# A change to a kernel

A Trainium2 kernel in Tile. Each change is traced through the code before it is run; then its result is given, and at the end why.

## The inputs

From the reference program:

~~~python
D_MODEL = 2048
BATCH = 1
SEQ = 256
DEPTH = 1
N_MIXERS = 3
PLE_DIM = 256
NORM_EPS = 1e-6
NEG_INF = -1e30
TINY = 1e-30
Q_BLOCK = 128
N_BUCKETS = 32
BUCKET_MAX_DIST = 2048
N_BIAS_HEADS = 16
LRU_WIDTH = D_MODEL
LRU_BLOCKS = 8
LRU_BLOCK_W = LRU_WIDTH // LRU_BLOCKS
CONV_W = 4
LRU_C = 8.0
DIL_PATTERNS = ((128, 1), (512, 4), (2048, 16))
N_DIL = len(DIL_PATTERNS)
DIL_HEADS = 16
DIL_HEAD_DIM = 64
DIL_WIDTH = DIL_HEADS * DIL_HEAD_DIM
DIL_IN_COLS = N_DIL * 3 * DIL_WIDTH + DIL_WIDTH
NSA_HEADS = 16
NSA_KV_GROUPS = 4
NSA_REP = NSA_HEADS // NSA_KV_GROUPS
NSA_HEAD_DIM = 128
NSA_WIDTH = NSA_HEADS * NSA_HEAD_DIM
NSA_KV_WIDTH = NSA_KV_GROUPS * NSA_HEAD_DIM
CMP_BLOCK = 32
CMP_STRIDE = 16
CMP_HIDDEN = 512
SEL_BLOCK = 64
SEL_TOPK = 16
WIN = 512
SEL_QCHUNK = 16
FORCE_BONUS = 1e4
NSA_SPLITS = (NSA_WIDTH,) + (NSA_KV_WIDTH,) * 6 + (3 * NSA_HEADS, NSA_WIDTH)
NSA_IN_COLS = sum(NSA_SPLITS)
N_BRANCHES = 3
POOL_WINDOWS = (2, 4, 8, 16)
N_POOL_GROUPS = 4
def setup_inputs(seed=0):
    out = dict(first_inputs(seed))
    for name, value in second_inputs(seed + 1).items():
        if name != "x":
            out[name + "_2"] = value
    return out
def setup_inputs(seed=0):
    import zlib
    import numpy as np
    out = dict(_drawn_inputs(seed))
    spreads = {}
    factors = {'a_b_r': 32.078, 'a_b_i': 8.0, 'pool_scale_2': 3.157, 'rel_bias_2': 2.752}
    for name, (base, spread) in spreads.items():
        noise = np.random.default_rng([zlib.crc32(name.encode()), seed]).standard_normal(out[name].shape)
        drawn = base * np.exp(spread * noise) if base else spread * noise
        out[name] = jnp.asarray(drawn.astype(out[name].dtype))
    for name, factor in factors.items():
        out[name] = (out[name] * factor).astype(out[name].dtype)
    return out
~~~

## The kernel

This version passes the check below. Parts that the changes do not touch are left out, as marked.

~~~python
import math
from contextlib import ExitStack
import numpy as np
import concourse.bass as bass
import concourse.tile as tile
from concourse import mybir
from concourse._compat import with_exitstack
F32 = mybir.dt.float32
F32R = mybir.dt.float32r
AF = mybir.ActivationFunctionType
ALU = mybir.AluOpType
AX = mybir.AxisListType
P = 128
T = 256
D = 2048
KT = D // P
EPS = 1e-6
NHEAD = 8
TOPK = 64
FLT_MASKED = -3.0e38
FLT_TAKEN = -3.4e38
NEG = -1.0e30
_VEC = {}
_NV = 0
for _n, _w in (("g_pre", 16), ("g_post", 16), ("cw", 64), ("cb", 16), ("br", 16), ("bi", 16),
               ("lam", 16), ("g0", 16), ("g1", 16), ("g2", 16), ("g3", 16), ("ps", 8),
               ("cw2", 24)):
# ... lines 28 to 34 stand in the diff
        self.chunks = chunks
        self.raw_bufs, self.hl_bufs = raw_bufs, hl_bufs
        self.pieces = [(c, p) for c, (_, n) in enumerate(chunks) for p in range(n)]
        self.raw, self.hl = {}, {}
        self.loaded = self.hi_done = self.lo_done = self.used = 0
    def load(self, parts=1, after_first=None):
        if self.loaded >= len(self.chunks):
            return
        ap, _ = self.chunks[self.loaded]
        t = self.pool.tile([P, 2048], F32, tag="wraw", bufs=self.raw_bufs, name=f"wraw{self.loaded}")
        w = ap.shape[1] // parts
        for i in range(parts):
            self.nc.sync.dma_start(t[:, i * w:(i + 1) * w], ap[:, i * w:(i + 1) * w])
            if after_first and i == 0:
                after_first()
        self.raw[self.loaded] = t
        self.loaded += 1
    def piece(self, i):
        c, p = self.pieces[i]
        ap, n = self.chunks[c]
        w = ap.shape[1] // n
        return c, p == n - 1, w, self.raw[c][:, p * w:(p + 1) * w]
    def split_hi(self):
        i = self.hi_done
        if i >= len(self.pieces):
            return 0.0
        _, _, w, src = self.piece(i)
        hi = self.pool.tile([P, 1024], F32R, tag="whi", bufs=self.hl_bufs, name=f"whi{i}")
        lo = self.pool.tile([P, 1024], F32R, tag="wlo", bufs=self.hl_bufs, name=f"wlo{i}")
        self.hl[i] = (hi[:, :w], lo[:, :w])
        self.nc.scalar.activation(hi[:, :w], src, AF.Copy)
        self.hi_done += 1
        return w / 1024
    def split_lo(self):
        i = self.lo_done
        if i >= self.hi_done:
            return 0.0
        c, last, w, src = self.piece(i)
        hi, lo = self.hl[i]
        self.nc.vector.tensor_tensor(lo, src, hi.bitcast(F32), op=ALU.subtract)
        self.lo_done += 1
        if last:
            del self.raw[c]
            self.load()
        return w / 1024
    def split(self):
        self.split_hi()
        self.split_lo()
    def split_first(self, parts):
        _, _, w, src = self.piece(0)
        hi = self.pool.tile([P, 1024], F32R, tag="whi", bufs=self.hl_bufs, name="whi0")
        lo = self.pool.tile([P, 1024], F32R, tag="wlo", bufs=self.hl_bufs, name="wlo0")
        self.hl[0] = (hi, lo)
        for i in range(parts):
            c = slice(i * w // parts, (i + 1) * w // parts)
            self.nc.scalar.activation(hi[:, c], src[:, c], AF.Copy)
            self.nc.vector.tensor_tensor(lo[:, c], src[:, c], hi[:, c].bitcast(F32), op=ALU.subtract)
        self.hi_done = self.lo_done = 1
    def take(self):
        while self.lo_done <= self.used:
            self.split_lo()
        hl = self.hl.pop(self.used)
        self.used += 1
        return hl
class Task:
    __slots__ = ("eng", "cost", "fn", "deps", "done", "take", "free")
    def __init__(self, eng, cost, fn, deps, take, free):
        self.eng, self.cost, self.fn, self.done = eng, cost, fn, None
        self.deps = [x for x in deps if x is not None]
        self.take, self.free = take or {}, free or {}
class Sched:
    LAG = {"PE": 3}
    def __init__(self, bufs):
        self.q, self.now = [], 0
        self.room = {"ACT": 0.0, "DVE": 0.0, "POOL": 0.0, "PE": 0.0}
        self.left = dict(bufs)
    def add(self, eng, cost, fn, *deps, take=None, free=None):
        t = Task(eng, cost, fn, deps, take, free)
        self.q.append(t)
        return t
# ... lines 115 to 156 left out
def tile_kernel(ctx: ExitStack, tc: tile.TileContext, d):
# ... lines 158 to 191 left out
    def add(name, lo=0, hi=None, pieces=2):
        for i in range(lo, d[name].shape[0] if hi is None else hi):
            chunks.append((d[name][i], pieces))
# ... lines 195 to 223 left out
    for q in range(4):
        add("up", 16 * q, 16 * q + 16)
# ... lines 226 to 230 left out
    X = sb.tile([P, KT, T], F32, name="X")
# ... lines 232 to 238 left out
    nc.sync.dma_start(X[:, 12:16, :], d["xT"][:, 12:16, :])
    nc.sync.dma_start(cst, d["cst"])
    pool_fix = cst[:, 0:4 * _POOL_FIX]
    ident = cst[:, 4 * _POOL_FIX:4 * _POOL_FIX + P]
    tri = cst[:, 4 * _POOL_FIX + P:4 * _POOL_FIX + 2 * P]
    def V(name, j, n=1):
        c = _VEC[name] + j
        return vec[:, c:c + n]
    one = sb.tile([P, 1], F32, name="one")
    pool.memset(one, 1.0)
    eps = sb.tile([P, 1], F32, name="eps")
    pool.memset(eps, EPS)
    def table(fn):
        act.activation(small(1, "tbl"), one, fn)
    table(AF.Sqrt)
    zero = sb.tile([P, 2 * T], mybir.dt.bfloat16, name="zero")
    dve.memset(zero, 0.0)
    def warm(n):
        b = bank()
        for _ in range(n):
            pe.matmul(b, zero[:, :P], zero, start=True, stop=True)
        S.free(ps=1)
    warm(9)
    class Group:
        def __init__(self, n):
            self.n = n
            S.make_room(ps=(n + 1) // 2)
            self.banks = [bank() for _ in range((n + 1) // 2)]
            self.begun = set()
        def ps(self, m):
            return self.banks[m // 2][:, m % 2, :]
        def mm(self, m, lhsT, rhs, stop):
            b = m // 2
            pe.matmul(self.ps(m), lhsT, rhs, start=b not in self.begun, stop=stop,
                      skip_group_check=True)
            self.begun.add(b)
        def mac(self, m, wh, wl, xh, xl, stop=False):
            self.mm(m, wh, xh, False)
            self.mm(m, wh, xl, False)
            self.mm(m, wl, xh, stop)
    class Wide:
        def __init__(self, n):
            self.n = n
            S.make_room(ps=n)
            self.banks = [bank() for _ in range(n)]
            self.begun = set()
        def mac(self, m, wh, wl, xhl, stop=False):
            pe.matmul(self.banks[m], wh, xhl, start=m not in self.begun, stop=False, skip_group_check=True)
            pe.matmul(self.banks[m][:, 0, :], wl, xhl[:, 0, :], start=False, stop=stop, skip_group_check=True)
            self.begun.add(m)
        def merged(self, box, name, *deps):
            def right():
                box[name] = t4(n=f"m{name}")
                for m in range(self.n):
                    act.activation(box[name][:, m, :], self.banks[m][:, 1, :], AF.Copy)
            def left():
                for m in range(self.n):
                    dve.tensor_tensor(box[name][:, m, :], box[name][:, m, :], self.banks[m][:, 0, :], op=ALU.add)
            return Dv(1.4, left, A(1.5, right, *deps, take=T4[1]), free=PS[self.n])
    class Tok:
        def __init__(self):
            S.make_room(ps=2)
            self.n = 4
            self.banks = [bank() for _ in range(2)]
            self.begun = set()
        def ps(self, t):
            return self.banks[t].rearrange("p a b -> p (a b)")
        def mac(self, t, wh, wl, xh, xl, stop=False):
            ts = slice(t * P, (t + 1) * P)
            o = self.ps(t)
            pe.matmul(o, xh[:, ts], wh, start=t not in self.begun, stop=False)
            pe.matmul(o, xh[:, ts], wl, start=False, stop=False)
            pe.matmul(o, xl[:, ts], wh, start=False, stop=stop)
            self.begun.add(t)
    def half(ap, t):
        return ap.rearrange("p a b -> p (a b)")[:, t * 512:(t + 1) * 512]
    def spread_row(row, lo, w):
        return bass.AP(tensor=row.tensor, offset=row.offset + lo, ap=[[0, P], [1, w]])
    def pumped(tiles):
        l = ws.split_lo()
# ... lines 319 to 325 stand in the diff
            hi, lo = ws.take()
            for a in range(per):
                kt = kts[p * per + a]
                x = rhs(kt)
                if isinstance(grp, Tok):
                    c = slice(a * 512, (a + 1) * 512)
                    for t in range(2):
                        grp.mac(t, hi[:, c], lo[:, c], *x[:2], kt == last_kt)
                    continue
                if isinstance(grp, Wide):
                    x = (x[2],)
# ... lines 337 to 350 stand in the diff
        S.flush()
        hl = [ws.take(), ws.take()]
        for b in range(2):
            for a in range(4):
                hi, lo = hl[a // 2]
                xh, xl = rhs(n - 4 + a)[:2]
                for m in (2 * b, 2 * b + 1):
                    c = (a % 2 * grp.n + m) * P
                    grp.mac(m, hi[:, c:c + P], lo[:, c:c + P], xh, xl, a == 3)
            evac(b)
    def rhs_of(h, ready=None):
        def get(k):
            if ready is not None:
                S.need(ready[k // 4])
            return h[:, 0, k, :], h[:, 1, k, :], h[:, :, k, :]
        return get
    def hl16(n):
        return sb.tile([P, 2, KT, T], F32R, tag="B32", bufs=2, name=n)
    def bc(ap, n):
        return ap[:, None, :].to_broadcast([P, n, T])
    def q4(h, n):
        return h[:, 0, 4 * n:4 * n + 4, :], h[:, 1, 4 * n:4 * n + 4, :]
    def hi_of(h, x):
        act.activation(h, x, AF.Copy)
    def lo_of(l, x, h):
        dve.tensor_tensor(l, x, h.bitcast(F32), op=ALU.subtract)
    def split_tasks(get, *deps, free=None):
        a = A(0.95, lambda: hi_of(get()[0], get()[2]), *deps)
        return Dv(1.13, lambda: lo_of(get()[1], get()[2], get()[0]), a, free=free)
    def hi_scaled(h, k, src, gname):
        act.activation(h[:, 0, k, :], src, AF.Copy, scale=V(gname, k))
    def lo_scaled(h, k, src, gname):
        dve.scalar_tensor_tensor(h[:, 1, k, :], src, V(gname, k), h[:, 0, k, :].bitcast(F32),
                                 op0=ALU.mult, op1=ALU.subtract)
    def scaled_tasks(h, k0, src, gname, *deps):
        def hi():
            for i in range(4):
                hi_scaled(h, k0 + i, src[:, i, :], gname)
        def lo():
            for i in range(4):
                lo_scaled(h, k0 + i, src[:, i, :], gname)
        return Dv(1.6, lo, A(1.6, hi, *deps))
    def scale_banks(dst, grp, r):
        for b in range(2):
            dve.tensor_tensor(dst[:, 2 * b:2 * b + 2, :], grp.banks[b], bc(r, 2), op=ALU.mult)
    class Norm:
        def __init__(self):
            self.acc = sb.tile([P, T], F32, tag="nacc", bufs=1, name=nm("nacc"))
            self.last = None
            self.n = 0
        def fold(self, sq):
            dve.tensor_tensor(sq[:, 0:2, :], sq[:, 0:2, :], sq[:, 2:4, :], op=ALU.add)
            if self.n == 0:
                dve.tensor_tensor(self.acc, sq[:, 0, :], sq[:, 1, :], op=ALU.add)
            else:
                dve.tensor_tensor(sq[:, 0, :], sq[:, 0, :], sq[:, 1, :], op=ALU.add)
                dve.tensor_tensor(self.acc, self.acc, sq[:, 0, :], op=ALU.add)
            self.n += 1
        def fold2(self, sq):
            dve.tensor_tensor(sq[:, 0, :], sq[:, 0, :], sq[:, 1, :], op=ALU.add)
            dve.tensor_tensor(self.acc, self.acc, sq[:, 0, :], op=ALU.add)
        def tasks(self, srcs, *deps):
            box = []
            def sq():
                box.append(t4(n="sq"))
                w = 4 // len(srcs)
                for i, s in enumerate(srcs):
                    act.activation(box[0][:, w * i:w * i + w, :], s, AF.Square)
            a = A(1.0, sq, *deps, take=T4[1])
            self.last = Dv(1.3, lambda: self.fold(box[0]), a, self.last, free=T4[1])
            return a
        def rstd(self, extra=(), wait=True, fill=(), idle=(0, 0)):
            box = {}
            def sums(ts, first, last):
                for i, s in enumerate(ts):
                    for b in range(2):
                        pe.matmul(box["bk"][:, 0, b:b + 1], s[:, b * P:(b + 1) * P], one,
                                  start=first and i == 0 and b == 0, stop=last and i == len(ts) - 1,
                                  skip_group_check=True)
            def total():
# ... lines 431 to 435 left out
            def root():
                box["w"] = small(2, "w")
                act.activation(box["w"], box["ps"], AF.Sqrt, scale=1.0 / D, bias=eps)
            def newton():
                v, w = small(2, "v"), box["w"]
                self.c = small(2, "c")
                dve.tensor_scalar(v, box["ps"], 1.0 / D, EPS, op0=ALU.mult, op1=ALU.add)
# ... lines 443 to 559 left out
    def ri(m):
# ... lines 561 to 571 left out
        for b in range(2):
            grp = Group(4)
            linear(grp, (0, 1), lambda k: (xb["h"][:, 2 * b + k, :], xb["l"][:, 2 * b + k, :]), 1, 1)
            sigs.append(A(1.8, lambda b=b, grp=grp: sig(b, grp), *sigs, take=T4[2 - 2 * b], free=PS[2]))
        S.free(T4=2)
# ... lines 577 to 611 left out
    for m in range(4):
        grp = Group(4)
        if m == 0:
            grp_g = Group(4)
            for c in range(4):
                linear(grp, range(4 * c, 4 * c + 4), rhsU, 2, KT - 1, ahead if c in (1, 2) else None)
                linear(grp_g, range(4 * c, 4 * c + 4), rhsU, 2, KT - 1)
# ... lines 619 to 623 left out
        full(grp, rhsU)
# ... lines 625 to 627 left out
        grp = Group(4)
        full(grp, rhsU)
# ... lines 630 to 644 left out
        grp = Group(4)
# ... lines 646 to 658 left out
        S.free(T4=1)
# ... lines 660 to 665 left out
        S.free(T4=1)
    grps = []
    for n in range(3):
        grps.append(Group(4))
        for c in range(3):
            linear(grps[n], range(4 * c, 4 * c + 4), rhsY, 2, KT - 1)
    for n, g in enumerate(grps):
        linear(g, range(12, 16), rhsY, 2, KT - 1)
# ... lines 674 to 681 left out
    def proj(n, half=None):
        if n not in pgrp:
            pgrp[n] = (Group(4), ws.take())
        grp, (hi, lo) = pgrp[n]
        for k in (0, 1) if half is None else (half,):
            for m in range(4):
                c = (4 * k + m) * P
                grp.mac(m, hi[:, c:c + P], lo[:, c:c + P], ph[:, k, :], pl[:, k, :], k == 1)
# ... lines 690 to 693 left out
        S.free(ps=2)
# ... lines 695 to 713 left out
    S.free(ps=2)
# ... lines 715 to 721 left out
    S.free(T2=2)
# ... lines 723 to 745 left out
    for n in range(4):
        g = Wide(4)
        full(g, rhsH)
# ... lines 749 to 773 left out
    def att_group(i0, n):
        g = Group(n)
        full(g, rhsG)
# ... lines 777 to 789 left out
    for c in range(4):
        for p in range(2):
            hi, lo = ws.take()
            for a in range(2):
                k = 4 * c + 2 * p + a
                wh, wl = hi[:, a * 272:(a + 1) * 272], lo[:, a * 272:(a + 1) * 272]
                for b in range(2):
# ... lines 797 to 799 left out
                    pe.matmul(vb[b], xl, wh, start=False, stop=k == KT - 1)
# ... lines 801 to 837 left out
        return Dv(0.65, acc, r, prev, free=dict(T2=1))
# ... lines 839 to 960 left out
    def pool_done(grp, n):
# ... lines 962 to 983 left out
        def hi():
# ... lines 985 to 988 left out
        d_ready[n] = Dv(1.13, lambda: lo_of(dhl[n][1], box["u"], dhl[n][0]), A(0.95, hi, *ws_, take=T4[2]),
                        free=T4[3])
    for n in range(2):
        g = Group(4)
        full(g, rhsG)
        pool_done(g, n)
    ys_ready = {}
    def pool_w():
        for p in range(2):
            hi, lo = ws.take()
# ... lines 999 to 1001 left out
            for a in range(2):
                g = 2 * p + a
                grp = Group(2)
                for k in range(2):
                    kk = 2 * a + k
                    for m in range(2):
                        c = ((a * 2 + k) * 2 + m) * P
                        grp.mac(m, hi[:, c:c + P], lo[:, c:c + P], dh[:, kk, :], dl[:, kk, :], k == 1)
# ... lines 1010 to 1021 left out
    def conv_done(m, grp):
# ... lines 1023 to 1040 left out
        def hi():
            hi_of(YS[:, 0, 8 + m, :], box["y"])
        def lo():
# ... lines 1044 to 1047 left out
        ys_ready.setdefault(2 + m // 4, []).append(Dv(0.35, lo, A(0.4, hi, y), free=dict(T1=1)))
    a_ready = {}
    for m in range(8):
        g = Group(3)
        full(g, rhsG)
# ... lines 1053 to 1066 left out
    M, m_ready = [None], {}
    def gate_done(n, g, gg):
        box = {}
        def load():
            box["b"] = t2(n="bg").rearrange("p a b -> p (a b)")
            nc.scalar.dma_start(box["b"], spread_row(d["bg"], n * D + g * 512, 512))
# ... lines 1073 to 1095 left out
    def turn_mix(g):
# ... lines 1097 to 1106 left out
        def hi():
            for b in range(2):
                hi_of(dst(0, b), box[b])
        def lo():
            for b in range(2):
                lo_of(dst(1, b), box[b], dst(0, b))
        m_ready[g] = Dv(1.4, lo, A(1.2, hi, Pe(1.0, tr, acc_t[g], take=PS[2], free=T4[1])), free=PS[2])
    for n in range(3):
# ... lines 1115 to 1117 left out
        for g in range(4):
            gg = Tok()
            full(gg, rhsG)
            box = gate_done(n, g, gg)
            gb = Tok()
            full(gb, rb, 8)
            branch_done(n, g, box, gb)
    S.free(T4=4)
# ... lines 1126 to 1139 left out
    for n in range(4):
# ... lines 1141 to 1145 left out
        full(g, rhsM)
# ... lines 1147 to 1149 left out
    def up(n, what):
        for i in range(4):
            (hi_scaled if what == "hi" else lo_scaled)(N, 4 * n + i, X[:, 4 * n + i, :], "g2")
    for b in range(2):
        hs, xs = slice(2 * b, 2 * b + 2), X[:, 2 * b:2 * b + 2, :]
        dve.tensor_tensor(yg[0][:, hs, :], yg[0][:, hs, :], bc(n3.pr, 2), op=ALU.mult)
        dve.tensor_tensor(xs, xs, yg[0][:, hs, :], op=ALU.add)
        for i in range(2 * b, 2 * b + 2):
            hi_scaled(N, i, X[:, i, :], "g2")
        if b == 0:
            S.need(r_copy)
        for i in range(2 * b, 2 * b + 2):
            lo_scaled(N, i, X[:, i, :], "g2")
    S.free(T4=1)
    pumped(8)
    res_mul(1, n3.r)
    res_add(1)
    up(1, "hi")
    scaled_copy(3, g, "g1")
    S.free(ps=2)
    res_mul(2, n3.r)
    up(1, "lo")
    res_add(2)
    def late(n, *deps):
        return Dv(1.6, lambda: up(n, "lo"), A(1.6, lambda: up(n, "hi"), *deps))
    n_ready = {0: None, 1: None, 2: late(2)}
    n_ready[3] = late(3, Dv(2.3, lambda: (res_mul(3, n3.r), res_add(3))))
    for n in range(4):
        norm.tasks([X[:, 4 * n:4 * n + 4, :]], n_ready[3])
    rhsN = rhs_of(N, n_ready)
    r4_done, n4 = [None], norm
    dacc, dacc_t = {}, {}
    ssq = [sb.tile([P, 4], F32, name=f"ssq{t}") for t in range(2)]
    gains, gains_ready = [], []
    def up_done(n, g, HD, ready):
        box = {}
        def rel():
            dve.scalar_tensor_tensor(box["t"], box["t"], 0.0, bc(n4.r, 4), op0=ALU.max, op1=ALU.mult)
        def sqr():
            act.activation(box["t"], box["t"], AF.Square)
        ready[n] = split_tasks(lambda: (*q4(HD, n), box["t"]), A(0.95, sqr, Dv(1.2, rel, r4_done[0], g.merged(box, "t"))),
                               free=T4[1])
    def x_half(n, t):
        return half(X[:, 4 * n:4 * n + 4, :], t)
    def turn(n):
        box = []
        def tr():
            for t in range(2):
                box.append(bank())
                o = box[t].rearrange("p a b -> p (a b)")
                for k in range(4):
                    pe.transpose(o[:, k * P:(k + 1) * P], X[:, 4 * n + k, t * P:(t + 1) * P], ident)
        def back():
            for t in range(2):
                act.activation(x_half(n, t), box[t].rearrange("p a b -> p (a b)"), AF.Copy)
        return A(1.2, back, Pe(1.0, tr, r4_done[0], n_ready[3], take=PS[2]), free=PS[2])
    def load_gains():
        for i in range(2):
            gains.append(sb.tile([P, 4, T], F32, tag="T4", bufs=T4_BUFS, name=f"g3_{i}"))
            nc.sync.dma_start(gains[i].rearrange("p a b -> p (a b)"), spread_row(d["g3"], i * 1024, 1024))
    def square(n, t):
        act.activation(sqd, half(dacc[n], t), AF.Square, accum_out=ssq[t][:, n:n + 1])
    def gain(n, t):
        dve.tensor_tensor(half(dacc[n], t), half(dacc[n], t), half(gains[n // 2], n % 2), op=ALU.mult)
    def down_done(q, n, g):
        def first():
            dacc[n] = t4(n="dacc")
            for t in range(2):
                act.activation(half(dacc[n], t), g.ps(t), AF.Copy)
        def more():
            for t in range(2):
                dve.tensor_tensor(half(dacc[n], t), half(dacc[n], t), g.ps(t), op=ALU.add)
        if q == 0:
            dacc_t[n] = A(1.2, first, take=T4[1], free=PS[2])
            return
        dacc_t[n] = Dv(1.3, more, dacc_t[n], free=PS[2])
        if q == 3:
            t = A(1.4, lambda: [square(n, t) for t in range(2)], dacc_t[n])
            Dv(1.3, lambda: [gain(n, t) for t in range(2)], t, gains_ready[0])
    sqd = sb.tile([P, 512], F32, tag="nacc", bufs=1, name="sqd")
    for q in range(4):
        HD = hl16(f"HD{q}")
# ... lines 1232 to 1238 stand in the diff
            up_done(n, g, HD, ready)
        if q == 0:
            for n in range(4):
                turn(n)
        if q == 2:
            gains_ready.append(A(0.1, load_gains, take=T4[2]))
        rh = rhs_of(HD, ready)
        for n in range(4):
            if q == 3 and n == 3:
                break
            g = Tok()
            full(g, rh)
            down_done(q, n, g)
    A(1.28, lambda: table(AF.Sqrt))
    g = Tok()
    for c in range(3):
        linear(g, range(4 * c, 4 * c + 4), rh, 2, KT - 1)
    S.flush()
    hl = [ws.take(), ws.take()]
    def finish(t):
        o = half(dacc[3], t)
        dve.tensor_tensor(o, o, g.ps(t), op=ALU.add)
        square(3, t)
        gain(3, t)
        s, w, v, r = small(1, "s"), small(1, "w"), small(1, "v"), small(1, "r")
        dve.reduce_sum(s, ssq[t], axis=AX.X)
        act.activation(w, s, AF.Sqrt, scale=1.0 / D, bias=eps)
        dve.tensor_scalar(v, s, 1.0 / D, EPS, op0=ALU.mult, op1=ALU.add)
        dve.reciprocal(w, w)
        dve.scalar_tensor_tensor(v, v, -0.5, w, op0=ALU.mult, op1=ALU.mult)
        dve.tensor_tensor(v, v, w, op=ALU.mult)
        dve.scalar_tensor_tensor(r, v, 1.5, w, op0=ALU.add, op1=ALU.mult)
        for n in range(4):
            xs = x_half(n, t)
            dve.scalar_tensor_tensor(xs, half(dacc[n], t), r, xs, op0=ALU.mult, op1=ALU.add)
            eng = nc.sync if n % 2 else nc.scalar
            eng.dma_start(d["out"][t * P:(t + 1) * P, n * 512:(n + 1) * 512], xs)
    for t in range(2):
        for a in range(4):
            hi, lo = hl[a // 2]
            c = slice(a % 2 * 512, (a % 2 + 1) * 512)
            g.mac(t, hi[:, c], lo[:, c], *rh(KT - 4 + a)[:2], a == 3)
        finish(t)
def _kchunks(w, groups, kper=4):
    k = w.shape[0] // P
    out = []
    for cols in groups:
        a = np.concatenate([w[:, c:c + P] for c in cols], axis=1)
# ... lines 1287 to 1292 stand in the diff
    t, f = a.shape
    return np.ascontiguousarray(a.T.reshape(f // P, P, t).transpose(1, 0, 2))
def _cols(v):
    return v.reshape(-1, P).T
def _bucket(dist):
    n = np.maximum(dist, 0)
    nf = np.maximum(n, 1).astype(np.float32)
    large = 16 + (np.log(nf / 16) / math.log(8) * 16).astype(np.int32)
    return np.where(n < 16, n, np.minimum(large, 31))
def _pack(i):
    a = {}
    x, pe_ = i["x"][0], i["p"][0, 0]
    a["xT"] = _featT(x)
    a["pT"] = _featT(pe_)
    g = i["norm_gains_2"][0]
    vecs = [i["norm_pre"][0], i["norm_post"][0], i["a_conv_w"][0].reshape(-1), i["a_conv_b"][0],
            i["a_b_r"][0].reshape(-1), i["a_b_i"][0].reshape(-1), i["a_lam"][0], g[0], g[1], g[2], g[3],
            i["pool_scale_2"][0], i["conv_w_2"][0].reshape(-1)]
    a["vec"] = np.ascontiguousarray(np.concatenate([_cols(v) for v in vecs], axis=1))
    w = i["a_w_in"][0]
    order = []
    for m in range(4):
        order += [[(4 * m + t) * P for t in range(4)], [D + (4 * m + t) * P for t in range(4)]]
    a["a_in"] = _kchunks(w, order)
    ri = np.concatenate([i["a_w_r"][0], i["a_w_i"][0]], axis=2)
    ri = ri.reshape(4, 2, 2, P, 512).transpose(0, 3, 1, 2, 4)
    a["a_ri"] = np.ascontiguousarray(ri.reshape(4, P, 2048))
    a["a_out"] = _kchunks(i["a_w_out"][0], _fours(D))
    w = i["ple_w_proj"][0].reshape(2, P, 2, 2, 512).transpose(2, 1, 3, 0, 4)
    a["ple_proj"] = np.ascontiguousarray(w.reshape(2, P, 2048))
    a["ple_gate"] = _kchunks(i["ple_w_gate"][0], _fours(D))
    w = i["w_in_2"][0]
    o_pool, o_u, o_c, o_b, o_q, o_k, o_v, o_qi, o_ki, o_wi = np.cumsum(
        [0, 1024, 1024, 1024, 1024, 1024, 256, 256, 1024, 64]).tolist()
    ki2 = np.concatenate([w[:, o_ki:o_ki + 64]] * 2, axis=1)
    att = np.concatenate([ki2, w[:, o_qi:o_qi + 1024], w[:, o_k:o_k + 256], w[:, o_q:o_q + 1024]], axis=1)
    a["att"] = _kchunks(att, _fours(2048))
    a["att3"] = _kchunks(att, [[16 * P, 17 * P, 18 * P]])
    vw = np.concatenate([w[:, o_v:o_v + 256], w[:, o_wi:o_wi + 16]], axis=1)
    vw = vw.reshape(4, 4, P, 272).transpose(0, 2, 1, 3)
    a["vwi"] = np.ascontiguousarray(vw.reshape(4, P, 4 * 272))
    a["pool_in"] = _kchunks(w, _fours(1024, o_pool))
    pw = i["pool_w_2"][0].reshape(4, 2, P, 256).transpose(2, 0, 1, 3)
    a["pool_w"] = np.ascontiguousarray(pw.reshape(1, P, 2048))
    a["conv_in"] = _kchunks(w, [[o_u + m * P, o_c + m * P, o_b + m * P] for m in range(8)])
# ... lines 1338 to 1344 stand in the diff
    fix = np.concatenate([w_ / np.minimum(t + 1, w_) for w_ in (2, 4, 8, 16)])
    tri = np.where(np.arange(P)[None, :] <= np.arange(P)[:, None], 0.0, FLT_MASKED)
    a["cst"] = np.concatenate([np.broadcast_to(fix, (P, 4 * _POOL_FIX)), np.eye(P), tri],
                              axis=1).astype(np.float32)
    rel = i["rel_bias_2"][_bucket(P + np.arange(P)[:, None] - np.arange(T)[None, :])]
    a["rel"] = np.ascontiguousarray(rel.reshape(P, T, 2, 4).transpose(2, 0, 3, 1))
    a["bg"] = np.ascontiguousarray(i["b_gate_2"][0].reshape(1, 3 * D))
    a["g3"] = np.ascontiguousarray(g[3].reshape(1, D))
    return a
def kernel(**inputs):
    import concourse.bacc as bacc
    from concourse.bass_utils import run_bass_kernel_spmd as run
    arrays = _pack({k: np.asarray(v) for k, v in inputs.items()})
    nc = bacc.Bacc("TRN2", target_bir_lowering=False, num_devices=1)
    d, feed = {}, {}
    for name, v in arrays.items():
        feed[f"in_{name}"] = v
        d[name] = nc.dram_tensor(f"in_{name}", v.shape, F32, kind="ExternalInput").ap()
    d["out"] = nc.dram_tensor("outT", (T, D), F32, kind="ExternalOutput").ap()
    with tile.TileContext(nc) as tc:
        tile_kernel(tc, d)
    r = run(nc, [feed], core_ids=[0])
    o = r.results[0]["outT"]
    return np.ascontiguousarray(o.reshape(1, T, D))
~~~

## The check

Each version is built for the chip and then run in the instruction-level simulator with its race detector on. The run must end, and the outputs must be finite and agree with the reference within bounds. A version can fail by a data race, a semaphore race, a deadlock, NaN or inf, wrong values, a read of memory that it has not written, or a refusal by the build. The simulator fills memory that was never written with NaN and refuses most reads of bytes that still belong to an earlier tile. Tile gives a tile its slot at its first write; tiles of one tag take their slots in the order in which the code first writes them, while other ready work may be reordered; a deadlock over slots is found when the kernel is built. The race detector takes semaphore waits and drains, with what follows from them, as order. Queue order serves between TensorE's matmuls and transposes, except in the row-tile case below; on another engine it does not order a compute instruction's write after an earlier compute instruction's read, whatever the distance. It also counts as data races, when nothing orders them, two engines on one PSUM bank and 32-partition quadrant, reads included; two matmuls from different row tiles of one tiling mode into one bank and quadrant; and two Pool instructions in which different Q7 cores both read or both write the same 16 partitions, the cores being counted from each operand's start partition. A wait on an engine's compute instruction covers its earlier compute instructions. Most reads of SBUF or PSUM bytes last written under another tensor's name are refused, padding included.

## Change 1, to the kernel above

~~~diff
--- before.py
+++ after.py
@@ -28,7 +28,7 @@
     _VEC[_n] = _NV
     _NV += _w
 _POOL_FIX = 16
-_ATT_GROUPS = 5
+_UP_ORDER = (1, 2, 4, 8)
 class Stream:
     def __init__(self, nc, pool, chunks, raw_bufs, hl_bufs):
         self.nc, self.pool = nc, pool
@@ -319,7 +319,9 @@
         h = ws.split_hi()
         us = tiles * 0.3275
         S.pump(us, ACT=0.95 * h, DVE=1.13 * l, PE=us - 0.7)
-    def linear(grp, kts, rhs, pieces, last_kt, before=None):
+    def tile_of(w, i, r):
+        return w[:, i // r * r * P + i % r:(i // r + 1) * r * P:r]
+    def linear(grp, kts, rhs, pieces, last_kt, before=None, order=1):
         kts = list(kts)
         per = len(kts) // pieces
         for p in range(pieces):
@@ -337,14 +339,13 @@
                 else:
                     x = x[:2]
                 for m in range(grp.n):
-                    c = (a * grp.n + m) * P
-                    grp.mac(m, hi[:, c:c + P], lo[:, c:c + P], *x, kt == last_kt)
+                    grp.mac(m, tile_of(hi, a * grp.n + m, order), tile_of(lo, a * grp.n + m, order), *x, kt == last_kt)
             if before is not None:
                 before(kts[p * per])
             pumped(per * grp.n)
-    def full(grp, rhs, n=KT):
+    def full(grp, rhs, n=KT, order=1):
         for c in range(n // 4):
-            linear(grp, range(4 * c, 4 * c + 4), rhs, 2, n - 1)
+            linear(grp, range(4 * c, 4 * c + 4), rhs, 2, n - 1, order=order)
     def full_by_bank(grp, rhs, evac, n=KT):
         for c in range(n // 4 - 1):
             linear(grp, range(4 * c, 4 * c + 4), rhs, 2, n - 1)
@@ -1232,7 +1233,7 @@
         ready = {}
         for n in range(4):
             g = Wide(4)
-            full(g, rhsN)
+            full(g, rhsN, order=_UP_ORDER[q])
             if r4_done[0] is None:
                 A(1.28, lambda: table(AF.Sqrt))
                 r4_done[0] = norm.rstd(wait=False)
@@ -1287,6 +1288,9 @@
         a = a.reshape(k // kper, kper, P, len(cols) * P).transpose(0, 2, 1, 3)
         out.append(a.reshape(k // kper, P, kper * len(cols) * P))
     return np.ascontiguousarray(np.concatenate(out, axis=0))
+def _interleave(w, r):
+    n, p, c = w.shape
+    return np.ascontiguousarray(w.reshape(n, p, c // (r * P), r, P).transpose(0, 1, 2, 4, 3).reshape(n, p, c))
 def _fours(m, base=0):
     return [[base + (4 * g + i) * P for i in range(4)] for g in range(m // (4 * P))]
 def _featT(a):
@@ -1338,7 +1342,8 @@
     a["gate"] = _kchunks(i["w_gate_2"][0], _fours(3 * D))
     a["branch"] = np.concatenate([_kchunks(i["w_branch_2"][0, n], _fours(D)) for n in range(3)])
     a["w_out"] = _kchunks(i["w_out_2"][0], _fours(D))
-    a["up"] = _kchunks(i["w_up_2"][0], _fours(4 * D))
+    w = _kchunks(i["w_up_2"][0], _fours(4 * D))
+    a["up"] = np.concatenate([_interleave(w[16 * q:16 * q + 16], _UP_ORDER[q]) for q in range(4)])
     w = i["w_down_2"][0]
     a["down"] = np.concatenate([_kchunks(w[q * D:(q + 1) * D], _fours(D)) for q in range(4)])
     t = np.arange(_POOL_FIX)
~~~

### Trace

1. The diff, hunk by hunk.
- Constants: `_ATT_GROUPS = 5` goes and `_UP_ORDER = (1, 2, 4, 8)` arrives.
- `linear`: new helper `tile_of(w, i, r)` and a new last parameter `order=1`. The stationary slices of `whi`/`wlo` now come from `tile_of`.
- `full`: takes `order` and passes it by keyword.
- Up loop: `full(g, rhsN, order=_UP_ORDER[q])`.
- Host: `_interleave(w, r)` reorders columns inside each chunk.
- `_pack`: `a["up"]` is built from four 16-chunk slices, each interleaved with its own `r`.
No tile, tag, semaphore or PSUM bank is added.

2. Does the default `order=1` reproduce the old address? With r = 1, `i // r * r * P + i % r` is i*P + 0, and the stop is (i+1)*P with step 1. The old form was `c = (a * grp.n + m) * P`, `c:c + P`. For Group(4), a=0 m=0 gives 0:128, and a=1 m=3 gives 896:1024. For Group(3) on `conv_in`, the piece is 1536/2 = 768 wide, and a=1 m=2 gives i=5, 640:768. For `linear(grp, (0, 1), ..., 1, 1)`, per = 2 and i runs 0..7, which is at most 1024. All are identical to before.

3. Is any caller disturbed by the signature? `linear(grp, ..., 2, KT - 1, ahead if c in (1, 2) else None)` passes `before` in sixth place, and `order` sits behind it. `full(gb, rb, 8)` still fills `n`. Printed calls to `full` and `linear` otherwise stop earlier. `full_by_bank` and the final `hl` loop use their own slices and never read `up` data, since the first serves a product before the up phase and the second serves `down`. They keep plain layout, and the host leaves those arrays plain.

4. Host layout. `_kchunks` gives chunks of kper * len(cols) * P = 4*4*128 = 2048 columns, ordered k-subtile first, then column tile: column (a4*4+m)*128 + j, with a4 in 0..3. `_interleave` reshapes to (n, 128, 2048/(r*128), r, 128) and swaps the last two axes. Tile t of a group, element j, lands at group*r*128 + j*r + t.
- r=1: unchanged.
- r=2: 8 groups of 256.
- r=4: 4 groups of 512.
- r=8: 2 groups of 1024.
Every division is exact, and shape and float32 dtype are kept, so `d["up"]` has its old shape.

5. Does a group straddle a piece? `add` uses pieces=2, so `piece(i)` has w = 1024 and starts at 0 or 1024. The r=8 groups are [0,1024) and [1024,2048), one per piece, and smaller groups divide 1024. Inside piece p, a in 0..1 stands for k-subtile 2p+a, which is `kts[p * per + a]` with per = 4/2 = 2. Group-local i = a*4+m therefore matches the tile number in the piece.

6. Device slices by hand.
- q=1, r=2: i=0 gives 0:256:2; i=5 gives 5//2*256 + 1 = 513, stop 768, step 2, so 513, 515, ..., 767, 128 elements. The host puts tile 5 in group 2 at offset 1: 512 + 2j + 1. Match.
- q=2, r=4: i=7 gives 512+3 = 515, stop 1024, step 4: 128 elements, last 1023. Match.
- q=3, r=8: i=0 gives 0:1024:8, 128 elements, last 1016; i=7 gives 7:1024:8, last 7+127*8 = 1023, 128 elements.
The stop minus start is not a multiple of the step when i%r > 0 (1017/8). The tensors are said to slice in NumPy fashion, and NumPy's count here is the ceiling, 128. A builder that rounded down would give 127; nothing printed indicates that.

7. Do the q indices pair with the chunks? `add("up", 16 * q, 16 * q + 16)` and the host's `w[16 * q:16 * q + 16]` cover the same 16. `_kchunks` appends 2048/(4*128) = 4 chunks for each of 16 column groups, so q owns column groups 4q..4q+3, and in the kernel four `Wide(4)` products consume 4 chunks each = 16. For q=0 the layout stays plain with order 1; for q=3, chunks 48..63 use 8 on both sides. The intervening `down` chunks come through `add` on another name and are not reordered.

8. Is the hi/lo split affected by the permutation? `activation(hi[:, :w], src, AF.Copy)` and the subtract are elementwise over all 1024 columns; both halves get the same order. All 1024 columns are written before any strided read, so no unwritten byte is read.

9. Legality of the stationary operand. `wh` becomes [128 partitions, step r, count 128] F32R in SBUF. Dim 0 still steps one row, the free step is at most 8 elements (32 bytes), and start offsets such as 7*4 = 28 bytes are multiples of the 4-byte element, as the Trainium skill's SBUF page requires. Its TensorE page ties column step limits to fast weight load, which fp32 does not use; 8 would lie inside them anyway. The moving operand `xhl` and the output banks keep their patterns, so N = 512 and one bank remain. The skill states no unit-step rule for fp32r weights.

10. Ordering. Strided reads lie inside the same `whi`/`wlo` tiles, whose slots are released after their accessors. A later split writes the slot only after those matmuls, with Tile's semaphores following tile accesses. Interleaving adds overlap in range only with other reads by TensorE. The order of matmuls, `begun` flags and start/stop are untouched, so PSUM accumulation is the same sum in the same order. `pumped(per * grp.n)` still gets 8 and the schedule stays put.

11. Names. `_ATT_GROUPS` appears nowhere in the printed lines after removal; the attention lines around `att_group` are left out, so a use there cannot be decided. `_UP_ORDER` is module level and visible to both the kernel and `_pack`. In `_pack`, `w` is overwritten by `w_up` and then by `w_down_2` before its next use; `conv_in` took its `w` earlier.

12. Weighing. The riskiest new access is `hi[:, 7:1024:8]` in q=3; it is met by the host's j*8+7 placement in a 1024-wide group that equals one piece. Remaining doubt is the builder's treatment of a stepped F32R stationary slice and an unseen use of the dropped constant. The forecast is that the version passes with the same values.

Verdict before the run: it passes the check (chance of passing: 88 in 100).

### Result

The version passed the check. It also gave the right result on a Trainium2 chip.

## Why change 1 passed

A near version was refused by the build:

~~~text
AssertionError: matmul: the stationary operand (lhsT) lowers to [[1024, 128], [4, 2], [8, 16], [1, 4]], which must be a [K, M] pattern with exactly one free dimension (got 4 dims including the partition dim); slice or rearrange lhsT so its free dims merge (the compiler back end: "RHS AP can only have one free dimension")
  line 1237, in tile_kernel: full(g, rhsN, order=_UP_ORDER[q])
  line 349, in full: linear(grp, range(4 * c, 4 * c + 4), rhs, 2, n - 1, order=order)
  line 343, in linear: grp.mac(m, strided(hi[:, c:c + P], order), strided(lo[:, c:c + P], order), *x, kt == last_kt)
[cut]
~~~

From that version to this one:

~~~diff
--- before.py
+++ after.py
@@ -320,6 +320,6 @@
         us = tiles * 0.3275
         S.pump(us, ACT=0.95 * h, DVE=1.13 * l, PE=us - 0.7)
-    def strided(w, r):
-        return w if r == 1 else w.rearrange("p (i r e) -> p r i e", r=r, e=4)
+    def tile_of(w, i, r):
+        return w[:, i // r * r * P + i % r:(i // r + 1) * r * P:r]
     def linear(grp, kts, rhs, pieces, last_kt, before=None, order=1):
         kts = list(kts)
@@ -340,6 +340,5 @@
                     x = x[:2]
                 for m in range(grp.n):
-                    c = (a * grp.n + m) * P
-                    grp.mac(m, strided(hi[:, c:c + P], order), strided(lo[:, c:c + P], order), *x, kt == last_kt)
+                    grp.mac(m, tile_of(hi, a * grp.n + m, order), tile_of(lo, a * grp.n + m, order), *x, kt == last_kt)
             if before is not None:
                 before(kts[p * per])
@@ -1290,7 +1289,7 @@
         out.append(a.reshape(k // kper, P, kper * len(cols) * P))
     return np.ascontiguousarray(np.concatenate(out, axis=0))
-def _columns(w, r):
-    k, m = w.shape
-    return w.reshape(k, m // P, r, P // (4 * r), 4).transpose(0, 1, 3, 2, 4).reshape(k, m)
+def _interleave(w, r):
+    n, p, c = w.shape
+    return np.ascontiguousarray(w.reshape(n, p, c // (r * P), r, P).transpose(0, 1, 2, 4, 3).reshape(n, p, c))
 def _fours(m, base=0):
     return [[base + (4 * g + i) * P for i in range(4)] for g in range(m // (4 * P))]
@@ -1344,6 +1343,6 @@
     a["branch"] = np.concatenate([_kchunks(i["w_branch_2"][0, n], _fours(D)) for n in range(3)])
     a["w_out"] = _kchunks(i["w_out_2"][0], _fours(D))
-    w = i["w_up_2"][0]
-    a["up"] = np.concatenate([_kchunks(_columns(w[:, q * D:(q + 1) * D], _UP_ORDER[q]), _fours(D)) for q in range(4)])
+    w = _kchunks(i["w_up_2"][0], _fours(4 * D))
+    a["up"] = np.concatenate([_interleave(w[16 * q:16 * q + 16], _UP_ORDER[q]) for q in range(4)])
     w = i["w_down_2"][0]
     a["down"] = np.concatenate([_kchunks(w[q * D:(q + 1) * D], _fours(D)) for q in range(4)])
~~~

The change could most easily have broken at the stationary operand of the up product. The message gives the rule: lhsT must be a [K, M] pattern with exactly one free dimension.

The near version used `w.rearrange("p (i r e) -> p r i e", r=r, e=4)`. With r=2 on a slice of 128 columns it yields 2, 16 and 4 elements at steps 4, 8 and 1. That is the refused `[[1024, 128], [4, 2], [8, 16], [1, 4]]`, with three free dims that do not merge. At q=0 `strided` returned `w` unchanged, so q=1 is the first order that can be refused.

This version takes `w[:, i // r * r * P + i % r:(i // r + 1) * r * P:r]`. It is one free dim of step r and count 128 for r = 1, 2, 4 and 8, so the rule is met.

The values hold because the host permutes to match. `_interleave` puts element j of tile t at group*r*128 + j*r + t, and the slice reads back exactly that. The widest group, 8*128 = 1024 columns, equals one piece, so no tile crosses `whi` or `wlo` buffers. The near version's `_columns` permuted only within 128 columns; whether its values were right is not run.

The trace in hindsight. Step 9 decided legality with "[128 partitions, step r, count 128]", yet it named no one-free-dimension rule, which the message supplies. Steps 4 to 7 decided the values, and their slices and counts recount correctly.

Step 9 is false in "so N = 512": `xhl[:, 0, :]` gives the `wl` matmul N = 256; only the `wh` matmul has 512.

Step 3 on where `full_by_bank` serves, and step 7 on "intervening `down` chunks", rest on left-out lines. The result settles the open doubts of steps 6, 11 and 12: the stepped F32R slice is accepted with count 128, and no missing `_ATT_GROUPS` stopped the run.

To carry over. When a change reorders stationary weights, write out the lowered pattern of lhsT and check that its free dims merge into one. Then check that the host permutation inverts the slice and that each interleaved group fits in one loaded piece.
